# A change to a kernel

A Trainium2 kernel in raw Bass. Each change is traced through the code before it is run; then its result is given, and at the end why.

## The inputs

From the reference program:

~~~python
D_MODEL = 1024
BATCH = 1
SEQ = 256
DEPTH = 1
DEC_BATCH = 8
DEC_SEQ = 4
PAST_LEN = 2048
PAGE_SIZE = 128
GDN_HEADS = 8
GDN_DK = 128
GDN_DV = 128
GDN_CONV = 4
GDN_CHUNK = 64
QK_W = GDN_HEADS * GDN_DK
V_W = GDN_HEADS * GDN_DV
QKV_W = 2 * QK_W + V_W
CONF_DIM = D_MODEL
CONF_WIDTH = 31
MEM_LEN = 256
XA_HEADS = 4
XA_DH = D_MODEL // XA_HEADS
N_EXPERTS = 32
TOP_K = 4
D_FF = D_MODEL
SWIGLU_ALPHA = 1.702
SWIGLU_LIMIT = 7.0
SPLITS = (QKV_W, QKV_W + V_W, QKV_W + V_W + GDN_HEADS, QKV_W + V_W + 2 * GDN_HEADS,
          QKV_W + V_W + 2 * GDN_HEADS + 2 * CONF_DIM)
N_IN = SPLITS[-1] + 2 * D_MODEL
kernel_name = "hybrid_gdn_conformer_memxattn_moe_step"
~~~

The reference program's inputs, by name, type and shape:

~~~text
x_prompt: float32 [1, 256, 1024]
x_sample: float32 [8, 4, 1024]
mem_prompt: float32 [1, 256, 1024]
state_gdn: float32 [1, 8, 8, 128, 128]
state_gdn_conv: float32 [1, 8, 3, 3072]
state_conf_conv: float32 [1, 8, 30, 1024]
cache_mem_k: float32 [1, 8, 256, 4, 256]
cache_mem_v: float32 [1, 8, 256, 4, 256]
norm_mix: float32 [1, 1024]
w_in: float32 [1, 1024, 8208]
gdn_conv_w: float32 [1, 4, 3072]
gdn_a_log: float32 [1, 8]
gdn_dt_bias: float32 [1, 8]
gdn_norm: float32 [1, 128]
gdn_o: float32 [1, 1024, 1024]
conf_conv_w: float32 [1, 31, 1024]
conf_conv_b: float32 [1, 1024]
conf_ln_g: float32 [1, 1024]
conf_ln_b: float32 [1, 1024]
conf_pw2: float32 [1, 1024, 1024]
conf_pw2_b: float32 [1, 1024]
w_out: float32 [1, 1024, 1024]
norm_xa: float32 [1, 1024]
norm_mem: float32 [1, 1024]
xa_q: float32 [1, 1024, 1024]
xa_kv: float32 [1, 1024, 2048]
xa_o: float32 [1, 1024, 1024]
norm_ffn: float32 [1, 1024]
router_w: float32 [1, 1024, 32]
router_b: float32 [1, 32]
moe_w1: float32 [1, 32, 1024, 2048]
moe_b1: float32 [1, 32, 2048]
moe_w2: float32 [1, 32, 1024, 1024]
moe_b2: float32 [1, 32, 1024]
norm_final: float32 [1024]
~~~

## The kernel

This version passes the check below. Parts that the changes do not touch are left out, as marked.

~~~python
from contextlib import ExitStack
import concourse.bass as bass
from concourse import mybir
F32 = mybir.dt.float32
I32 = mybir.dt.int32
BF16 = mybir.dt.bfloat16
ALU = mybir.AluOpType
ACT = mybir.ActivationFunctionType
AX = mybir.AxisListType.X
P = 128
D = 1024
KC = D // P
SEQ, NB, DT = 256, 8, 4
NS = NB * DT
T = SEQ + NS
TT = (T + P - 1) // P
TROWS = [P, P, NS]
H = 8
# ... lines 19 to 30 left out
LEVELS = 7
# ... lines 32 to 34 left out
def build(nc, d):
    with ExitStack() as ctx:
        def sb(name, shape, dt=F32):
            return ctx.enter_context(nc.sbuf_tensor(name, shape, dt))
        def sem(name):
            return ctx.enter_context(nc.semaphore(name))
        bank = [ctx.enter_context(nc.psum_tensor(f"bank{i}", [P, 512], F32)) for i in range(8)]
        ident = sb("ident", [P, P])
        ones = sb("ones", [P, P])
        level_mask = sb("level_mask", [P, LEVELS, P])
        causal = sb("causal", [P, 2, P])
# ... lines 46 to 64 left out
        A_CV = A_Z + KC * T
        A_SA = A_CV + KC * CLEN
        A_SB = A_SA + KC * T
# ... lines 68 to 128 left out
        def wide(n):
            return ring[:, n % RING, :].rearrange("p (k n) -> p k n", k=2)
        w_here = [sem(f"w_here{i}") for i in range(RING)]
        w_free = sem("w_free")
        ld_x, ld_par, ld_conf, ld_gdn, ld_small = [sem(f"ld_{n}") for n in ("x", "par", "conf", "gdn", "small")]
        ld_mem, ld_state, masks_made, pads_made, tr_done, proj_done = [
            sem(n) for n in ["ld_mem", "ld_state", "masks_made", "pads_made", "tr_done", "proj_done"]]
        sq_made, sq_used, root_in, root_made, norm_made, act_self = [
            sem(n) for n in ["sq_made", "sq_used", "root_in", "root_made", "norm_made", "act_self"]]
        dve_self, pool_self, sig_made, acc_made, ab_done, ab_dve = [
            sem(n) for n in ["dve_self", "pool_self", "sig_made", "acc_made", "ab_done", "ab_dve"]]
        ab_act, g_pe, g_dve, g_act, g_pool, st_out = [
            sem(n) for n in ["ab_act", "g_pe", "g_dve", "g_act", "g_pool", "st_out"]]
        stores, conf_tail_made, gdn_tail_made, conf_s_made, conf_made, conv_made = [
            sem(n) for n in ["stores", "conf_tail_made", "gdn_tail_made", "conf_s_made", "conf_made", "conv_made"]]
        mean_done, mean_read, centred, scaled, silu_made, st_conf_rows = [
            sem(n) for n in ["mean_done", "mean_read", "centred", "scaled", "silu_made", "st_conf_rows"]]
        st_gdn_rows, l2_read, l2_root, gl_made, banks_clear, gc_done = [
            sem(n) for n in ["st_gdn_rows", "l2_read", "l2_root", "gl_made", "banks_clear", "gc_done"]]
        gc_read, unit_made, o_made, scores_done, max_made, exp_made = [
            sem(n) for n in ["gc_read", "unit_made", "o_made", "scores_done", "max_made", "exp_made"]]
        probs_made, pt_done, pt_made, xo_done, xo_made, s_scores = [
            sem(n) for n in ["probs_made", "pt_done", "pt_made", "xo_done", "xo_made", "s_scores"]]
        sT_made, v_used, logits_done, chosen_made, counts_done, rounds_made = [
            sem(n) for n in ["sT_made", "v_used", "logits_done", "chosen_made", "counts_done", "rounds_made"]]
        p_made, pg_made, xg_done, xg_evac, gate_made, sigm_made = [
            sem(n) for n in ["p_made", "pg_made", "xg_done", "xg_evac", "gate_made", "sigm_made"]]
        act_made, ysb_made, yt_done, ytok_evac, cg_done, cg_evac = [
            sem(n) for n in ["act_made", "ysb_made", "yt_done", "ytok_evac", "cg_done", "cg_evac"]]
        scat_done, scat_add, ex_self, ex_pe, ex_dve, ex_actv = [
            sem(n) for n in ["scat_done", "scat_add", "ex_self", "ex_pe", "ex_dve", "ex_actv"]]
        lo_made, hi_made, gates_made, gates_T_done, gates_T_made, b2_done = [
# ... lines 161 to 166 stand in the diff
        z_made, l2_done, l2_inv = [sem(n) for n in ["z_made", "l2_done", "l2_inv"]]
        tr_free = [sem(f"tr_free{i}") for i in range(2)]
        proj_free = [sem(f"proj_free{i}") for i in range(4)]
        def chain(eng, s):
            n = {}
            def link(ins, signal=None, value=None, wait=True, lag=0):
                to = s if signal is None else signal
                n[to.name] = n.get(to.name, 0) + 1
                ins.then_inc(to, 1)
                if wait:
# ... lines 177 to 226 left out
        w3 = TT * P
        G = {}
        for n, name in enumerate(["decay", "mt", "pt", "x", "y", "ct0"]):
            G[name] = hflat[:, n * w3:(n + 1) * w3].rearrange("p (a b) -> p a b", a=TT)
# ... lines 231 to 234 left out
        gl_wide, beta_wide = [SC_flat[:, w3 * i:w3 * (i + 1)].rearrange("p (a b) -> p a b", a=TT) for i in range(2)]
        for n, name in enumerate(["ct1", "kbg", "kd", "vb", "nwt", "qg", "eg", "xt"]):
            G[name] = at(A_CV + n * w3, TT, P)
        states = at(A_CV + 8 * w3, NB, P)
        rest = at(A_CV + 8 * w3 + NB * P, 368)
        assert 8 * w3 + NB * P + 368 <= KC * CLEN
# ... lines 241 to 243 left out
        vn_s = rest[0:NS, 160:288]
        k_last = rest[0:NS, 288:289]
        k_last_p = rest[0:NS, 292:324]
        s_one, vn0, vn1 = sg[:, 0, 0:P], sg[:, 0, P:2 * P], sg[:, 1, 0:P]
        s_fin = sg[:, 1, P:2 * P]
        small = at(A_SB + KC * T, 264)
        def small3(i):
            return small[:, i:i + 24].rearrange("p (t n) -> p t n", t=TT)
        ab = small[:, 0:48].rearrange("p (t n) -> p t n", t=TT)
        beta, gl, gc, kb_s, tmp_a, tmp_b = [small3(48 + 24 * i) for i in range(6)]
        ea = small[:, 192:200]
# ... lines 255 to 307 left out
        XDVE = {"onehot": 4, "xg": 9, "gate": 11, "act": 15, "cg": 16, "y": 18, "add": 19}
# ... lines 309 to 317 left out
        def flat3(ap):
            return ap.rearrange("p k n -> p (k n)")
        def load_rounds(eng, e):
            return (eng.value_load(rounds[0:1, 0, bass.ds(e, 1)], min_val=0, max_val=(T - 1) // CAP),
                    eng.value_load(rounds[0:1, 1, bass.ds(e, 1)], min_val=0, max_val=E * (T - 1) // CAP))
        def bank_rows(eng, n, rows):
            eng.wait_ge(tr_done, n + 1)
            return bank[4 + n % 2][0:rows, :]
# ... lines 326 to 335 stand in the diff
            return range(0, 1) if ab_ == "a" else range(1, TT if l == 1 else 2)
        def step(eng, s, steps, h, name):
            eng.wait_ge(s, len(steps) * h + steps.index(name) + 1)
        tile_cols = [slice(0, P), slice(P, 2 * P), slice(2 * P, T)]
        def piece_read(n):
            if n >= NP_XO:
                return proj_done, J_XO + 2 * (n - NP_XO) + 2
            if n >= NP_CACHE + NB:
# ... lines 344 to 353 left out
        def _(sp):
            for n, src in enumerate(pieces):
# ... lines 356 to 361 left out
                if n == N_HELD:
                    step(sp, g_pe, PE_STEPS, H - 1, "wide_out")
# ... lines 364 to 381 left out
        def _(pool):
            own = chain(pool, pool_self)
            own(pool.memset(ident[:, :], 0.0))
            own(pool.affine_select(out=ident[:, :], in_=ident[:, :], compare_op=ALU.not_equal, fill=1.0,
                                   base=0, pattern=[[-1, P]], channel_multiplier=1))
            own(pool.memset(ones[:, :], 1.0), masks_made)
            own(pool.memset(level_mask[:, :, :], 0.0))
            for l in range(LEVELS):
                s = 1 << l
                m = level_mask[:, l, :].rearrange("p (b h i) -> p b h i", h=2, i=s)[:, :, 1, :]
# ... lines 392 to 396 left out
            own(pool.memset(causal[:, :, :], 0.0))
            own(pool.memset(causal[:, 0, :], 1.0))
            own(pool.affine_select(out=causal[:, 0, :], in_=causal[:, 0, :], compare_op=ALU.is_ge, fill=0.0,
                                   base=0, pattern=[[1, P]], channel_multiplier=-1))
            own(pool.tensor_tensor(causal[0:NS, 1, 0:NS], level_mask[0:NS, 0, 0:NS], level_mask[0:NS, 1, 0:NS], ALU.add))
            own(pool.tensor_tensor(causal[0:NS, 1, 0:NS], causal[0:NS, 1, 0:NS], ident[0:NS, 0:NS], ALU.add))
# ... lines 403 to 413 left out
            own(pool.memset(small[:, :], 0.0), masks_made)
# ... lines 415 to 419 left out
            for j in range(CW):
# ... lines 421 to 428 left out
                for lo, hi, c0 in wj:
                    w = prm[:, c0:c0 + hi - lo].unsqueeze(2).unsqueeze(3).to_broadcast((P, hi - lo, NB, DT))
# ... lines 431 to 433 left out
                if j:
                    a = conf_acc.rearrange("p c b s -> p (c b s)")
                    t = conf_tmp.rearrange("p c b s -> p (c b s)")
                    own(pool.tensor_tensor(a, a, t, ALU.add), conf_s_made if j == CW - 1 else pool_self)
            for c in range(KC):
                pool.wait_ge(sig_made, KC + c + 1)
                job_left(pool, J_Z + c)
                own(pool.tensor_tensor(zs[:, c, :], zs[:, c, :], sg[:, c % 2, :], ALU.mult), z_made)
            def load_states(h):
                pool.dma_start(states, d["state_gdn"][0, :, h].rearrange("b k v -> k b v")).then_inc(ld_state, 16)
# ... lines 444 to 475 stand in the diff
                    pool.wait_ge(logits_done, 1)
                pool.wait_ge(w_here[w_slot(k)], w_count(k))
                w = ring[:, w_slot(k), :]
                pool.tensor_tensor(w_lo[k], w, high(w), ALU.subtract).then_inc(lo_made, 1)
        @block.tensor
        def _(pe):
            mm, tp = nc.tensor.matmul, nc.tensor.transpose
            tr = [0]
            def turn(srcs, rows=None, step_=None):
# ... lines 485 to 489 left out
                for src, r in srcs:
                    m_ = src.shape[1]
                    last = tp(bank[4 + n % 2][0:m_, c:c + r], src, ident[0:r, 0:r])
# ... lines 493 to 517 left out
            for kind, srcs, dst, shape in in_jobs:
                if kind not in seen_load:
                    pe.wait_ge(*loads[kind])
                    seen_load.add(kind)
# ... lines 522 to 574 left out
            for t in range(TT):
                last = mm(bank[7][:, 8 * t:8 * t + 8], causal[:, t // 2, :], gl[:, t, :], start=True, stop=True)
            last.then_inc(gc_done, 1)
            def tiles(b, lhsT, rhs, n=TT, small=True):
                for t in range(n):
                    r = P if t < 2 or not small else NS
                    last = mm(bank[b][0:r, P * t:P * t + r], lhsT(t), rhs(t), start=True, stop=True)
                return last
            r_ = lambda t: P if t < 2 else NS
# ... lines 584 to 595 stand in the diff
                    last = tp(bank[5][0:r_(t), P * t:P * (t + 1)], qkv[:, 2 * H + h, tile_cols[t]], ident[:, :])
# ... lines 597 to 610 stand in the diff
                    if l == 1:
                        A_("x0")
                    for c in "ab":
                        if l > 1:
                            D_(f"x{c}{l - 1}")
                        for t in chain_tiles(c, l):
                            last = mm(bank[Y_BANK[c]][:, P * t:P * (t + 1)], ct[:, t, :], G["x"][:, t, :], start=True, stop=True)
                        last.then_inc(g_pe, 1)
                    if l == 2:
                        D_("columns")
                        D_("xtb1")
                        mm(bank[5][:, 3 * P:3 * P + NS], G["kbg"][0:NS, 2, :], G["xt"][0:NS, 2, 0:NS], start=True, stop=True)
                        mm(bank[5][:, 0:NS], G["vb"][0:NS, 2, :], G["xt"][0:NS, 2, 0:NS],
                           start=True, stop=True).then_inc(g_pe, 1)
                    if l == 3:
                        D_("wq")
                        pe.wait_ge(ld_state, 16 * (h + 1))
                    if l in (3, 4):
                        for b in range(4 * (l - 3), 4 * (l - 2)):
                            last = mm(bank[4][:, 8 * b:8 * b + 8], states[:, b, :],
# ... lines 631 to 633 left out
                    if l == 5:
                        D_("vnT")
                        tp(bank[5][0:NS, P:2 * P], vnT_s, ident[:, :]).then_inc(g_pe, 1)
                    if l == 6:
                        D_("wide")
                        for i in range(2):
                            last = mm(bank[4 + i][:, :], G["kd"][0:NS, 2, :],
                                      v_wide[:, 4 * i:4 * i + 4, :].rearrange("p b n -> p (b n)"), start=True, stop=True)
# ... lines 642 to 647 stand in the diff
                            for t in chain_tiles(c, l):
                                mm(bank[X_BANK[c]][:, P * t:P * (t + 1)], G["xt"][:, t, :], G["y"][:, t, :], start=True, stop=True)
                        for t in chain_tiles(c, l):
                            last = mm(bank[Z_BANK[c]][:, P * t:P * (t + 1)], G["y"][:, t, :], G["xt"][:, t, :],
                                      start=True, stop=True)
                        last.then_inc(g_pe, 1)
                D_(f"xtb{LEVELS - 1}")
                mm(bank[6][:, 3 * P:4 * P], G["kbg"][:, 1, :], G["xt"][:, 1, :], start=True, stop=True).then_inc(g_pe, 1)
                mm(bank[7][:, 0:P], G["xt"][:, 0, :], G["vb"][:, 0, :], start=True, stop=True).then_inc(g_pe, 1)
                if h + 1 < H:
                    head_rows(h + 1)
                D_("vn0")
                mm(bank[7][:, P:2 * P], G["kd"][:, 0, :], vn0, start=True, stop=True).then_inc(g_pe, 1)
                if h + 1 < H:
                    head_scores(h + 1)
                A_("nwt")
                A_("s1")
                mm(bank[7][:, 2 * P:3 * P], G["xt"][:, 1, :], G["vb"][:, 1, :], start=True, stop=False)
                mm(bank[7][:, 2 * P:3 * P], G["nwt"][:, 1, :], s_one, start=False, stop=True).then_inc(g_pe, 1)
                D_("vn1")
                mm(bank[6][:, 0:P], vn0, G["pt"][:, 0, :], start=True, stop=True)
                mm(bank[6][:, P:2 * P], s_one, G["qg"][:, 1, :], start=True, stop=False)
# ... lines 670 to 679 stand in the diff
            project(J_O, NP_O, 4, lambda k: qkv[:, 2 * H + k, 0:T])
            job_left(pe, J_OUT - 4), job_left(pe, J_OUT - 3), job_left(pe, J_OUT - 2), job_left(pe, J_OUT - 1)
            project(J_OUT, NP_OUT, 4, lambda k: gate_a[:, k, :])
            pe.wait_ge(ld_mem, 16)
            for t in range(2):
                for half in range(2):
                    turn([(mem_rows[:, t, P * (4 * half + i):P * (4 * half + i + 1)], P) for i in range(4)])
            sum_squares(7, KC, ML)
# ... lines 688 to 719 left out
            def attend(u):
# ... lines 721 to 724 left out
                for m in range(2):
                    last = tp(bank[2 + u % 2][:, P * m:P * (m + 1)], probs[:, u % 2, P * m:P * (m + 1)], ident[:, :])
# ... lines 727 to 734 left out
            def turn_keys(b):
                piece(NP_CACHE + b)
                for t in range(2):
                    for half in range(2):
                        turn([(wide(NP_CACHE + b)[:, t, P * (4 * half + i):P * (4 * half + i + 1)], P) for i in range(4)])
# ... lines 740 to 760 left out
            for m in range(2):
                last = tp(bank[7][:, P * m:P * (m + 1)], probs[:, 0, P * m:P * (m + 1)], ident[:, :])
            last.then_inc(scores_done, 1)
            pe.wait_ge(probs_made, NU + 1)
            for m in range(2):
                last = tp(bank[6][:, P * m:P * (m + 1)], probs[:, 1, P * m:P * (m + 1)], ident[:, :])
# ... lines 767 to 796 left out
            for t in range(TT):
# ... lines 798 to 800 left out
                mm(bank[7][0:r, E * t:E * (t + 1)], causal[0:r, 0, 0:r], chosen[0:r, t, :], start=(t == 0), stop=True)
# ... lines 802 to 806 left out
            for t in range(TT):
                last = tp(bank[0][0:E, P * t:P * t + TROWS[t]], gates_[0:TROWS[t], t, :], ident[0:TROWS[t], 0:TROWS[t]])
# ... lines 809 to 851 left out
            def turn_gates(pg_, signal):
                for t in range(TT):
                    r = TROWS[t]
                    last = (tp if t else mm)(bank[5][0:CAP, P * t:P * t + r], pg_[0:r, t, :], ident[0:r, 0:r])
# ... lines 856 to 862 left out
            def extra(e, first):
                n, r0 = load_rounds(pe, e)
                with pe.If(n > 0):
                    with pe.Fori(0, n) as j:
# ... lines 867 to 880 left out
                        for c in range(KC):
                            if c >= 2:
                                pe.wait_ge(ex_dve, r * XD + XDVE["add"] + c - 2)
# ... lines 884 to 929 left out
        def _(act):
# ... lines 931 to 971 left out
            act.dma_start(rbias[:, :], d["router_b"].to_broadcast((P, E))).then_inc(ld_small, 16)
            act.dma_start(abias[:, 0, :], d["gdn_dt_bias"].to_broadcast((P, H))).then_inc(ld_small, 16)
            act.dma_start(abias[:, 1, :], d["gdn_a_log"].to_broadcast((P, H))).then_inc(ld_small, 16)
# ... lines 975 to 1043 left out
            own(A(beta, ab[:, :, H:2 * H], ACT.Sigmoid), ab_act)
            own(A(tmp_a, tmp_a, ACT.Exp, scale=-1.0))
            own(A(ea, abias[:, 1, :], ACT.Exp))
# ... lines 1047 to 1049 left out
                    squares(lambda k: qkv[:, n, 0:T], 1)
                root[0] += 1
                act.wait_ge(root_in, root[0])
                A(SC[0:count, 2, :], SC[0:count, 2, :], ACT.Sqrt).then_inc(root_made, 1)
            act.wait_ge(conv_made, QC)
            l2(0, 2 * H)
            act.wait_ge(gc_read, 1)
            own(A(tmp_a, gc, ACT.Exp), ab_act)
            for h in range(H):
# ... lines 1059 to 1070 stand in the diff
                    for c in "ab":
                        t_ = chain_tiles(c, l)
                        P_(f"y{c}{l}")
                        A(flat("y")[:, P * t_[0]:P * (t_[-1] + 1)], bank[Y_BANK[c]][:, P * t_[0]:P * (t_[-1] + 1)],
                          ACT.Copy).then_inc(g_act, 1)
                    if l == 2:
                        P_("w_s")
                        A(flat("nwt")[:, SEQ:T], bank[5][:, 3 * P:3 * P + NS], ACT.Copy, scale=-1.0).then_inc(g_act, 1)
                    if l == 4:
                        P_("sample")
                        A(w_q_s.rearrange("p b i s -> p (b i s)"), bank[4][:, 0:64], ACT.Copy).then_inc(g_act, 1)
                P_("w")
# ... lines 1083 to 1089 stand in the diff
            act.wait_ge(tr_free[0], 17)
            act.wait_ge(tr_free[1], 17)
            squares(lambda k: memT[:, k, :], KC, ML)
            take_root(ML)
            for j in range(J_OUT + 4, J_OUT + 8):
                job_left(act, j)
            squares(lambda k: xT[:, k, :])
            take_root()
# ... lines 1098 to 1113 left out
            for u in range(2 * XH + 1):
                if u < 2 * XH:
# ... lines 1116 to 1118 left out
                    own(A(probs[:, u % 2, :], bank[u % 2][:, 0:ML], ACT.Exp, bias=stat[:, u:u + 1], scale=sc,
# ... lines 1120 to 1136 left out
            own(A(probs[:, 1, :], bank[7][:, 0:ML], ACT.Exp, bias=stat[:, u:u + 1], scale=sc,
# ... lines 1138 to 1150 left out
            own(A(gates_, gates_, ACT.Exp), exp_made)
# ... lines 1152 to 1211 left out
            act.wait_ge(st_out, 16 * H)
            act.wait_ge(st_prompt, 16 * H)
        @block.vector
        def _(dve):
            own = chain(dve, dve_self)
            V = nc.vector
            tt, ts, stt, cp = V.tensor_tensor, V.tensor_scalar, V.scalar_tensor_tensor, V.tensor_copy
            sq, root, norm = [0], [0], [0]
            def norm_root(b, scale, eps, n=KC, cols_=T):
# ... lines 1221 to 1223 left out
                ts(SC[:, 2, 0:cols_], bank[b][:, 0:cols_], scale, eps, ALU.mult, ALU.add).then_inc(root_in, 1)
# ... lines 1225 to 1233 left out
            def read_bank(n, dst, shape, rows=P, w=512):
                dve.wait_ge(tr_done, n + 1)
                own(cp(dst, view(4 + n % 2, rows, w, shape)), tr_free[n % 2], n // 2 + 1)
# ... lines 1237 to 1239 left out
            for c in range(KC):
# ... lines 1241 to 1248 left out
                own(cp(conf_tail[:, c, 0:CM], cvx[:, c, SEQ:CM + SEQ]), proj_free[(j + 2) % 4], (j + 2) // 4 + 1)
                own(cp(s4(conf_tail[:, c, CM:CM + NS]), conf_new(c)), conf_tail_made)
            for c in range(0, KC, 2):
                pair = [(c + i, bank[6 + i][:, 0:SEQ]) for i in range(2)]
                for k, acc in pair:
                    own(ts(acc, cvx[:, k, 0:SEQ], conf_w(0, k), vec("conf_conv_b", k), ALU.mult, ALU.add), lag=1)
                for j in range(1, CW):
                    for k, acc in pair:
                        own(stt(acc, cvx[:, k, j:j + SEQ], conf_w(j, k), acc, ALU.mult, ALU.add), lag=1)
                for k, acc in pair:
                    own(cp(cvx[:, k, 0:SEQ], acc))
            dve.wait_ge(conf_s_made, 1)
            for c in range(KC):
                own(ts(s4(cvx[:, c, SEQ:T]), conf_acc[:, c], vec("conf_conv_b", c), None, ALU.add), conf_made)
            dve.wait_ge(mean_done, 1)
            own(ts(SC[:, 2, :], bank[6][:, 0:T], 1.0 / D, None, ALU.mult), mean_read)
            for k in range(KC):
                own(tt(cvx[:, k, 0:T], cvx[:, k, 0:T], SC[:, 2, :], ALU.subtract), centred, wait=False)
            norm_root(6, 1.0 / D, 1e-5)
            def silu(k):
# ... lines 1269 to 1271 left out
                own(stt(cvx[:, k, 0:T], cvx[:, k, 0:T], vec("conf_ln_b", k), sg[:, k % 2, :], ALU.add, ALU.mult),
                    silu_made if k < KC - 1 else norm_made, norm[0] if k == KC - 1 else None, wait=(k == KC - 1))
            for k in range(KC):
                own(stt(cvx[:, k, 0:T], cvx[:, k, 0:T], vec("conf_ln_g", k), SC[:, 2, :], ALU.mult, ALU.mult), scaled,
                    wait=False)
# ... lines 1277 to 1284 left out
            def gate_conf(c):
                j = J_PW2 + c
                job_ready(dve, j)
                own(stt(gate_b[:, c, :], proj_bank(j), vec("conf_pw2_b", c), gate_b[:, c, :], ALU.add, ALU.mult),
                    proj_free[j % 4], j // 4 + 1)
            for c in range(QC):
                acc = bank[6 + c % 2][:, 0:SEQ]
                acs = s4(bank[6 + c % 2][:, SEQ:T])
                own(ts(acc, qkv[:, c, 0:SEQ], gdn_w(0, c), None, ALU.mult), lag=1)
                own(ts(acs, gdn_hist[:, c, :, 0:DT], gdn_w(0, c), None, ALU.mult), lag=1)
                for i in range(1, GC):
                    own(stt(acc, qkv[:, c, i:i + SEQ], gdn_w(i, c), acc, ALU.mult, ALU.add), lag=1)
                    if i < GC - 1:
                        own(stt(acs, gdn_hist[:, c, :, i:i + DT], gdn_w(i, c), acs, ALU.mult, ALU.add), lag=1)
                    else:
                        own(stt(acs, gdn_hist[:, c, :, i:i + DT], gdn_w(i, c), acs, ALU.mult, ALU.add), acc_made, wait=False)
# ... lines 1301 to 1304 left out
                if c == QC - KC:
                    dve.wait_ge(ab_done, 1)
                    dve.wait_ge(masks_made, 2)
                    own(cp(ab[:, 0:2, :].rearrange("p t n -> p (t n)"), bank[4][:, 0:32]))
                    own(cp(ab[0:NS, 2, :], bank[4][0:NS, 32:48]))
                    own(tt(tmp_b, ab[:, :, 0:H], abias[:, 0:1, :].to_broadcast((P, TT, H)), ALU.add))
# ... lines 1311 to 1313 left out
            def l2(n0, count, scale, eps, spread_to):
                sq[0] += count
                root[0] += 1
                for r, f in spread_to:
                    own(ts(row_sel[0:count, r, :], ident[0:count, r].unsqueeze(2).to_broadcast((count, r.stop - r.start, P)),
                           f, None, ALU.mult))
                dve.wait_ge(sq_used, sq[0])
                ts(SC[0:count, 2, :], bank[6][0:count, 0:T], scale, eps, ALU.mult, ALU.add).then_inc(root_in, 1)
# ... lines 1322 to 1324 left out
            for n in range(2 * H):
                dve.wait_ge(l2_done, n + 1)
                own(tt(qkv[:, n, 0:T], qkv[:, n, 0:T], bank[4 + n % 2][:, 0:T], ALU.mult), l2_read, wait=False)
            for b in (2, 3):
                last = own(V.memset(bank[b][:, 2 * P:3 * P], 0.0), banks_clear if b == 3 else dve_self)
            dve.wait_ge(ab_act, 2)
            own(stt(tmp_b, tmp_b, 0.0, tmp_a, ALU.max, ALU.add))
            own(stt(gl, tmp_b, -1.0, ea.unsqueeze(1).to_broadcast((P, TT, H)), ALU.mult, ALU.mult), gl_made)
            dve.wait_ge(gc_done, 1)
            own(cp(gc, bank[7][:, 0:24].rearrange("p (t n) -> p t n", t=TT)), gc_read)
            dve.wait_ge(ab_act, 3)
# ... lines 1336 to 1367 stand in the diff
                        s_ = slice(P * t_[0], P * (t_[-1] + 1))
                        P_(f"z{c}{l}")
                        if l < LEVELS - 1:
                            own(tt(fl("x")[:, s_], fl("x")[:, s_], bank[X_BANK[c]][:, s_], ALU.subtract),
# ... lines 1372 to 1377 stand in the diff
                        A_("nwt_s")
                        own(cp(w_q[:, :, 0, :], s4(fl("nwt")[:, SEQ:T])), g_dve)
                    if l == 4:
                        A_("ws")
                        own(tt(s4(vnT_s), s4(bank[5][:, 0:NS]), w_q_s[:, :, 0, :], ALU.add), g_dve)
                    if l == 5:
                        P_("vnt")
                        own(cp(vn_s, bank[5][0:NS, P:2 * P]), g_dve)
                        own(tt(v_wide, vn_s.unsqueeze(1).to_broadcast((NS, NB, P)),
# ... lines 1387 to 1404 stand in the diff
            l2(2 * H, H, 1.0 / P, 1e-6, ((slice(0, H), 1.0),))
            for n in range(H):
                m = 2 * H + n
                dve.wait_ge(l2_done, m + 1)
                own(stt(qkv[:, m, 0:T], qkv[:, m, 0:T], vec("gdn_norm", 0), bank[4 + n % 2][:, 0:T], ALU.mult, ALU.mult),
                    l2_read)
                own(tt(qkv[:, m, 0:T], qkv[:, m, 0:T], zs[:, n, :], ALU.mult), o_made, wait=False)
            for c in range(KC):
# ... lines 1413 to 1415 left out
                own(tt(gate_a[:, c, :], gate_a[:, c, :], gate_b[:, c, :], ALU.add), proj_free[j % 4], j // 4 + 1)
            def residual(j0):
                for c in range(KC):
                    j = j0 + c
                    job_ready(dve, j)
                    own(tt(xT[:, c, :], xT[:, c, :], proj_bank(j), ALU.add), proj_free[j % 4], j // 4 + 1)
# ... lines 1422 to 1427 left out
            def row_max(u, b):
                own(V.tensor_reduce(stat[:, 32 + u:33 + u], bank[b][:, 0:ML], AX, ALU.max))
                own(ts(stat[:, u:u + 1], stat[:, 32 + u:33 + u], -sc, None, ALU.mult), max_made)
            def divide(u, p_):
                dve.wait_ge(exp_made, u + 1)
                own(V.reciprocal(stat[:, 16 + u:17 + u], stat[:, 16 + u:17 + u]))
                own(ts(probs[:, p_, :], probs[:, p_, :], stat[:, 16 + u:17 + u], None, ALU.mult), probs_made)
            def values_low(b):
# ... lines 1436 to 1439 left out
                tt(v_lo[b % 2], ring[:, n % RING, :], high(ring[:, n % RING, :]), ALU.subtract).then_inc(v_lo_made, 1)
            NU = 2 * XH
            for u in range(NU + 1):
# ... lines 1443 to 1450 left out
                if u:
# ... lines 1452 to 1456 left out
                    own(cp(probsT[:, v % 2], bank[2 + v % 2][:, 0:ML].rearrange("p (m n) -> p m n", m=2)), pt_made)
# ... lines 1458 to 1464 left out
            own(cp(pT_hi, pT_sum))
            own(tt(pT_lo, pT_sum, pT_hi, ALU.subtract), pt_made)
# ... lines 1467 to 1470 left out
            for i in (0, 2, 4):
                r = TROWS[i // 2]
                dve.wait_ge(tr_done, 70 + i + 1)
                own(cp(tok_hi[0:r, i // 2, 0:512], bank[4 + i % 2][0:r, :]))
                own(tt(tok_lo[0:r, i // 2, 0:512], bank[4 + i % 2][0:r, :], tok_hi[0:r, i // 2, 0:512], ALU.subtract),
                    tr_free[0], (70 + i) // 2 + 1)
                dve.wait_ge(hi_made, i // 2 + 1)
                own(tt(tok_lo[0:r, i // 2, 512:D], bank[5][0:r, :], tok_hi[0:r, i // 2, 512:D], ALU.subtract),
# ... lines 1479 to 1483 left out
            for t in range(TT):
                r = TROWS[t]
                own(tt(logits[0:r, t, :], bank[6][0:r, E * t:E * (t + 1)], rbias[0:r, :], ALU.add))
                own(V.max(top[0:r, t, :], logits[0:r, t, :]))
            fourth = top[:, :, TOPK - 1:TOPK].to_broadcast((P, TT, E))
            first_ = top[:, :, 0:1].to_broadcast((P, TT, E))
            own(tt(chosen, logits, fourth, ALU.is_gt))
            own(tt(run_a, logits, fourth, ALU.is_equal))
            own(cp(ties, run_a))
            own(V.tensor_reduce(need, chosen, AX, ALU.add))
            own(ts(need, need, -1.0, float(TOPK), ALU.mult, ALU.add))
            def running(a, b, n, rows):
                s = 1
                while s < n:
                    own(cp(b[rows, :, 0:s], a[rows, :, 0:s]))
                    own(tt(b[rows, :, s:n], a[rows, :, s:n], a[rows, :, 0:n - s], ALU.add))
# ... lines 1500 to 1503 left out
            own(tt(run, run, need.unsqueeze(2).to_broadcast((P, TT, E)), ALU.is_le))
            own(tt(run, run, ties, ALU.mult))
            own(tt(chosen, chosen, run, ALU.add), chosen_made)
            own(tt(gates_, logits, first_, ALU.subtract), max_made)
            dve.wait_ge(exp_made, NU + 2)
            own(tt(gates_, gates_, chosen, ALU.mult))
            own(V.tensor_reduce(need, gates_, AX, ALU.add))
            own(V.reciprocal(need, need))
            own(tt(gates_, gates_, need.unsqueeze(2).to_broadcast((P, TT, E)), ALU.mult), gates_made)
            dve.wait_ge(gates_T_done, 1)
            own(cp(gates_T, bank[0][0:E, 0:T]), gates_T_made)
# ... lines 1515 to 1518 left out
            for t in range(TT):
                r = TROWS[t]
                own(tt(place[0:r, t, :], bank[7][0:r, E * t:E * (t + 1)], chosen[0:r, t, :], ALU.mult))
                own(ts(place[0:r, t, :], place[0:r, t, :], -1.0, None, ALU.add))
            cnt = bank[7][0:1, E * TT:E * (TT + 1)]
            own(ts(rounds_f[:, 0, :], cnt, float(CAP), None, ALU.is_gt))
            for j in range(2, (T - 1) // CAP + 1):
                own(stt(rounds_f[:, 0, :], cnt, float(CAP * j), rounds_f[:, 0, :], ALU.is_gt, ALU.add))
            own(cp(rounds_f[:, 1, :], rounds_f[:, 0, :]))
            r_ = running(rounds_f[:, 1:2, :], rounds_f[:, 2:3, :], E, slice(0, 1))
            own(tt(rounds_f[:, 3:4, :], r_, rounds_f[:, 0:1, :], ALU.subtract))
            own(cp(rounds[:, 0, :], rounds_f[:, 0, :]))
            own(cp(rounds[:, 1, :], rounds_f[:, 3, :]), rounds_made)
            for c in range(KC):
                dve.wait_ge(b2_done, c + 1)
                own(tt(xT[:, c, :], xT[:, c, :], bank[4 + c % 2][:, 0:T], ALU.add), b2_added)
            def one_hot(dst, place_, t):
                r = TROWS[t]
                return ts(dst[0:r, t, :], slot_id[0:r, :], place_(t, r), None, ALU.is_equal)
            def gate_hot(dst, place_, e, t):
                r = TROWS[t]
                return ts(dst[0:r, t, :], slot_id[0:r, :], place_(t, r), gates_[0:r, t, bass.ds(e, 1)],
                          ALU.is_equal, ALU.mult)
            def bias1(e, lin):
                return prm[:, bass.ds(e * 16 + (B1O + 8 * lin), 8)].unsqueeze(2).to_broadcast((P, FC, CAP))
            def swiglu(e, link, first_sig, sig_wait, act_out, last_sig):
                hb = lambda i: bank[1 + i][:, 0:FC * CAP].rearrange("p (f n) -> p f n", f=FC)
                g3, l3 = gate_.rearrange("p (f n) -> p f n", f=FC), lin_.rearrange("p (f n) -> p f n", f=FC)
                link(tt(g3, hb(0), bias1(e, 0), ALU.add))
                link(ts(gate_, gate_, 7.0, None, ALU.min), first_sig)
                link(tt(l3, hb(1), bias1(e, 1), ALU.add))
                link(ts(lin_, lin_, 7.0, -7.0, ALU.min, ALU.max))
                link(stt(lin_, lin_, 1.0, gate_, ALU.add, ALU.mult))
                sig_wait()
                link(tt(act_out.rearrange("p f n -> p (f n)"), lin_, sig_, ALU.mult), last_sig)
            def low(e, k):
                w = ring[:, w_slot(k), :]
                dve.wait_ge(w_here[w_slot(k)], e * 16 + w_count(k))
                tt(w_lo[k], w, high(w), ALU.subtract).then_inc(lo_made, 1)
            def extra(e, first):
                n, r0 = load_rounds(dve, e)
                with dve.If(n > 0):
                    pc = lambda t, r: ex_place[0:r, t:t + 1]
                    c0 = [0]
                    with dve.Fori(0, n) as j:
# ... lines 1564 to 1568 left out
                        link(ts(ex_place, place[:, :, bass.ds(e, 1)].rearrange("p t o -> p (t o)"),
                                ex_off[:, bass.ds(e, 1)], None, ALU.subtract))
# ... lines 1571 to 1575 left out
                        link(ts(ex_off[:, bass.ds(e, 1)], ex_off[:, bass.ds(e, 1)], float(CAP), None, ALU.add))
                        dve.wait_ge(ex_pe, r * XP + XPE["gather"])
                        link(cp(flat3(ex_xg_hi), bank[0][:, 0:KC * CAP]))
# ... lines 1579 to 1583 left out
                        link(tt(ex_cg_lo, bank[5][0:CAP, 0:T], ex_cg_hi, ALU.subtract))
                        dve.wait_ge(ex_actv, r * XA + XACT["y"])
                        for i in range(2):
                            c_ = slice(512 * i, 512 * i + 512)
                            link(tt(ex_y_lo[:, c_], bank[3 * i][0:CAP, :], ex_y_hi[:, c_], ALU.subtract))
                        assert c0[0] == XDVE["y"]
                        for c in range(KC):
                            dve.wait_ge(ex_pe, r * XP + XPE["scatter"] + c)
                            link(tt(xT[:, c, :], xT[:, c, :], bank[4 + c % 2][:, 0:T], ALU.add))
# ... lines 1593 to 1599 left out
            def y_low(e):
                dve.wait_ge(yhi_evac, e)
                for i in range(2):
                    c_ = slice(512 * i, 512 * i + 512)
                    last = tt(y_lo[:, c_], bank[6 + i][0:CAP, :], y_hi[:, c_], ALU.subtract)
                last.then_inc(ylo_made, 1)
            def cg_low(e):
                dve.wait_ge(cg_evac, e)
                tt(cg_lo, bank[5][0:CAP, 0:T], cg_hi, ALU.subtract).then_inc(cgl_made, 1)
            def add_in(e):
                for c in range(KC):
                    dve.wait_ge(scat_done, e * 8 - 8 + (c + 1))
                    tt(xT[:, c, :], xT[:, c, :], bank[4 + c % 2][:, 0:T], ALU.add).then_inc(scat_add, 1)
            def expert(e, first, last_one, at_):
# ... lines 1614 to 1637 left out
                if not last_one:
                    dve.wait_ge(xg_done, e + 2)
                    cp(flat3(xg_hi), bank[0][:, 0:KC * CAP]).then_inc(xg_evac, 1)
# ... lines 1641 to 1646 left out
            for t in range(TT):
                ins = one_hot(onehot, lambda t, r: place[0:r, t, 0:1], t)
                own(ins, p_made if t == 2 else dve_self)
            dve.wait_ge(xg_done, 1)
            own(cp(flat3(xg_hi), bank[0][:, 0:KC * CAP]), xg_evac)
# ... lines 1652 to 1664 left out
            for i in (0, 2, 4):
                r = TROWS[i // 2]
                dve.wait_ge(tr_done, 76 + i + 1)
                own(cp(y_rows[0:r, i // 2, 0:512], bank[4 + i % 2][0:r, :]), tr_free[0], (76 + i) // 2 + 1)
# ... lines 1669 to 1690 left out
~~~

## The check

Each version is built for the chip and then run in the instruction-level simulator with its race detector on. The run must end, and the outputs must be finite and agree with the reference within bounds. A version can fail by a data race, a semaphore race, a deadlock, NaN or inf, wrong values, a read of memory that it has not written, or a refusal by the build. The simulator fills memory that was never written with NaN and refuses most reads of bytes that still belong to an earlier tile. The race detector takes semaphore waits and drains, with what follows from them, as order. Queue order serves between TensorE's matmuls and transposes, except in the row-tile case below; on another engine it does not order a compute instruction's write after an earlier compute instruction's read, whatever the distance. It also counts as data races, when nothing orders them, two engines on one PSUM bank and 32-partition quadrant, reads included; two matmuls from different row tiles of one tiling mode into one bank and quadrant; and two Pool instructions in which different Q7 cores both read or both write the same 16 partitions, the cores being counted from each operand's start partition. A wait on an engine's compute instruction covers its earlier compute instructions. Most reads of SBUF or PSUM bytes last written under another tensor's name are refused, padding included.

## Change 1, to the kernel above

~~~diff
--- before.py
+++ after.py
@@ -161,6 +161,7 @@
             sem(n) for n in ["lo_made", "hi_made", "gates_made", "gates_T_done", "gates_T_made", "b2_done"]]
         b2_added, ld_b2, xlo_evac, yhi_evac, ylo_made, cgl_made = [
             sem(n) for n in ["b2_added", "ld_b2", "xlo_evac", "yhi_evac", "ylo_made", "cgl_made"]]
+        scores_rows, decay_in, decay_exp, xt_start = [sem(n) for n in ["scores_rows", "decay_in", "decay_exp", "xt_start"]]
         rows_done, kv_turned, spread_made, decayed_states, st_prompt = [
             sem(n) for n in ["rows_done", "kv_turned", "spread_made", "decayed_states", "st_prompt"]]
         v_lo_made = sem("v_lo_made")
@@ -326,10 +327,10 @@
         PE_STEPS = (["turned", "ya1", "yb1", "za1", "zb1", "ya2", "yb2", "w_s", "za2", "zb2", "ya3", "yb3", "za3", "zb3",
                      "ya4", "yb4", "sample", "za4", "zb4", "ya5", "yb5", "vnt", "za5", "zb5", "ya6", "yb6", "wide_out",
                      "za6", "zb6", "w", "vn0", "s1", "vn1", "out"])
-        DVE_STEPS = (["decay_in", "decayed", "xt0", "columns", "xa1", "xta1", "xb1", "xtb1", "xa2", "xta2", "xb2", "xtb2",
+        DVE_STEPS = (["pt", "xa1", "xta1", "xb1", "xtb1", "columns", "xa2", "xta2", "xb2", "xtb2",
                       "wq", "xa3", "xta3", "xb3", "xtb3", "xa4", "xta4", "xb4", "xtb4", "vnT", "xa5", "xta5", "xb5",
-                      "xtb5", "vn_s", "wide", "xta6", "xtb6", "vn0", "vn1", "states", "head"])
-        ACT_STEPS = (["eg", "exp", "x0", "ya1", "yb1", "ya2", "yb2", "nwt_s", "ya3", "yb3", "ya4", "yb4", "ws",
+                      "xtb5", "vn_s", "wide", "xta6", "xtb6", "vn0", "vn1", "head", "states"])
+        ACT_STEPS = (["eg", "x0", "ya1", "yb1", "ya2", "yb2", "nwt_s", "ya3", "yb3", "ya4", "yb4", "ws",
                       "ya5", "yb5", "ya6", "yb6", "nwt", "s1"])
         Y_BANK, X_BANK, Z_BANK = {"a": 7, "b": 0}, {"a": 6, "b": 1}, {"a": 2, "b": 3}
         def chain_tiles(ab_, l):
@@ -444,32 +445,36 @@
             def spread(h):
                 own(pool.tensor_copy(gl_wide, gl[:, :, h:h + 1].to_broadcast((P, TT, P))))
                 own(pool.tensor_copy(beta_wide, beta[:, :, h:h + 1].to_broadcast((P, TT, P))), spread_made)
+            def states_out(h):
+                step(pool, g_dve, DVE_STEPS, h, "head")
+                pool.dma_start(d["out_state_p"][0, 0, h], s_fin).then_inc(st_prompt, 16)
+                step(pool, g_dve, DVE_STEPS, h, "states")
+                pool.dma_start(d["out_state_s"][0, :, h].rearrange("b k v -> k b v"), states).then_inc(st_out, 16)
             pool.wait_ge(ab_act, 1)
             pool.wait_ge(gl_made, 1)
             pool.wait_ge(l2_read, 2 * H)
             spread(0)
             load_states(0)
             for h in range(H):
-                step(pool, g_dve, DVE_STEPS, h, "xt0")
+                pool.wait_ge(xt_start, h + 1)
                 for l in range(1, LEVELS):
+                    if l == 3 and h:
+                        states_out(h - 1)
                     if l >= 3:
                         step(pool, g_pe, PE_STEPS, h, f"yb{l - 2}")
                     n = TT if l == 1 else 2
                     ct = G["ct0"] if l % 2 else G["ct1"]
                     m = level_mask[:, l:l + 1, :].to_broadcast((P, n, P))
                     own(pool.tensor_tensor(ct[:, 0:n, :], G["mt"][:, 0:n, :], m, ALU.mult), g_pool)
+                    if l == 3 and h:
+                        pool.wait_ge(st_out, 16 * h)
+                        load_states(h)
                 step(pool, g_pe, PE_STEPS, h, "sample")
                 own(pool.tensor_tensor(states, states, G["eg"][:, 2, DT - 1:NS:DT].unsqueeze(2).to_broadcast((P, NB, P)),
                                        ALU.mult), decayed_states)
                 if h + 1 < H:
                     spread(h + 1)
-                step(pool, g_dve, DVE_STEPS, h, "states")
-                pool.dma_start(d["out_state_s"][0, :, h].rearrange("b k v -> k b v"), states).then_inc(st_out, 16)
-                step(pool, g_dve, DVE_STEPS, h, "head")
-                pool.dma_start(d["out_state_p"][0, 0, h], s_fin).then_inc(st_prompt, 16)
-                pool.wait_ge(st_out, 16 * (h + 1))
-                if h + 1 < H:
-                    load_states(h + 1)
+            states_out(H - 1)
             pool.wait_ge(proj_done, J_XO + 8)
             for k in range(KC):
                 if k == W_LO_ARENA:
@@ -584,12 +589,12 @@
             def head_rows(h):
                 pe.wait_ge(spread_made, h + 1)
                 tiles(0, lambda t: gl_wide[:, t, :], lambda t: causal[:, t // 2, :], small=False)
-                tiles(1, lambda t: beta_wide[:, t, :], lambda t: ident[:, :], small=False)
+                tiles(1, lambda t: beta_wide[:, t, :], lambda t: ident[:, :], small=False).then_inc(rows_done, 1)
             def head_scores(h):
                 q_ = lambda t: qkv[:, h, tile_cols[t]]
                 k_ = lambda t: qkv[:, H + h, tile_cols[t]]
                 tiles(2, k_, k_)
-                tiles(3, k_, q_).then_inc(rows_done, 1)
+                tiles(3, k_, q_).then_inc(scores_rows, 1)
             def head_columns(h):
                 for t in range(TT):
                     tp(bank[4][0:r_(t), P * t:P * (t + 1)], qkv[:, H + h, tile_cols[t]], ident[:, :])
@@ -597,14 +602,18 @@
                 last.then_inc(kv_turned, 1)
             head_rows(0)
             head_scores(0)
-            head_columns(0)
             for h in range(H):
                 D_ = lambda name: step(pe, g_dve, DVE_STEPS, h, name)
                 A_ = lambda name: step(pe, g_act, ACT_STEPS, h, name)
-                D_("xt0")
+                if h:
+                    step(pe, g_dve, DVE_STEPS, h - 1, "head")
+                pe.wait_ge(xt_start, h + 1)
                 for t in range(TT):
                     last = tp(bank[6][:, P * t:P * (t + 1)], G["xt"][:, t, :], ident[:, :])
                 last.then_inc(g_pe, 1)
+                if h:
+                    step(pe, g_dve, DVE_STEPS, h - 1, "states")
+                head_columns(h)
                 for l in range(1, LEVELS):
                     ct = G["ct0"] if l % 2 else G["ct1"]
                     pe.wait_ge(g_pool, (LEVELS - 1) * h + l)
@@ -642,6 +651,8 @@
                         last.then_inc(g_pe, 1)
                     for c in "ab":
                         A_(f"y{c}{l}")
+                        if l == 1:
+                            D_("pt")
                         if l > 1:
                             D_(f"xt{c}{l - 1}")
                         if l < LEVELS - 1:
@@ -670,10 +681,7 @@
                 mm(bank[6][:, P:2 * P], vn1, G["pt"][:, 1, :], start=False, stop=True)
                 mm(bank[6][:, 2 * P:2 * P + NS], vn_s, G["pt"][0:NS, 2, 0:NS], start=True, stop=True)
                 mm(bank[7][:, 3 * P:4 * P], G["kd"][:, 1, :], vn1, start=True, stop=True).then_inc(g_pe, 1)
-                D_("states")
-                if h + 1 < H:
-                    head_columns(h + 1)
-                D_("head")
+            step(pe, g_dve, DVE_STEPS, H - 1, "states")
             l2_sums(H)
             l2_spread(2 * H, H)
             pe.wait_ge(o_made, H)
@@ -1059,12 +1067,11 @@
                 D_ = lambda name: step(act, g_dve, DVE_STEPS, h, name)
                 P_ = lambda name: step(act, g_pe, PE_STEPS, h, name)
                 flat = lambda n_: G[n_].rearrange("p a b -> p (a b)")
-                act.wait_ge(rows_done, h + 1)
+                act.wait_ge(decay_in, h + 1)
+                A(flat("decay"), flat("decay"), ACT.Exp).then_inc(decay_exp, 1)
                 if h:
-                    step(act, g_dve, DVE_STEPS, h - 1, "head")
+                    step(act, g_dve, DVE_STEPS, h - 1, "states")
                 A(flat("eg"), bank[0][:, 0:w3], ACT.Exp).then_inc(g_act, 1)
-                D_("decay_in")
-                A(flat("decay"), flat("decay"), ACT.Exp).then_inc(g_act, 1)
                 P_("turned")
                 A(flat("x"), bank[6][:, 0:w3], ACT.Copy).then_inc(g_act, 1)
                 for l in range(1, LEVELS):
@@ -1083,7 +1090,7 @@
                 A(flat("nwt")[:, P:2 * P], bank[6][:, 3 * P:4 * P], ACT.Copy, scale=-1.0).then_inc(g_act, 1)
                 P_("s1")
                 A(s_one, bank[7][:, P:2 * P], ACT.Copy).then_inc(g_act, 1)
-            step(act, g_dve, DVE_STEPS, H - 1, "head")
+            step(act, g_dve, DVE_STEPS, H - 1, "states")
             l2(2 * H, H)
             act.wait_ge(proj_done, J_OUT)
             act.dma_start(mem_rows[:, :, :], d["mem_prompt"][0].rearrange("(t p) n -> p t n", p=P)).then_inc(ld_mem, 16)
@@ -1336,32 +1343,40 @@
             own(tt(kb_s, tmp_a, beta, ALU.mult))
             def tile_rows(t):
                 return slice(0, P if t < 2 else NS)
+            fl = lambda n_: G[n_].rearrange("p a b -> p (a b)")
+            def decay_start(h):
+                dve.wait_ge(rows_done, h + 1)
+                for t in range(TT):
+                    last = ts(G["decay"][:, t, :], bank[0][:, P * t:P * (t + 1)], gc[:, t, h:h + 1], 0.0, ALU.subtract, ALU.min)
+                own(last, decay_in)
+            def key_products(h):
+                dve.wait_ge(scores_rows, h + 1)
+                own(cp(fl("mt"), bank[2][:, 0:w3]))
+                own(tt(fl("mt"), bank[1][:, 0:w3], fl("mt"), ALU.mult))
+            def inverse_start(h):
+                dve.wait_ge(decay_exp, h + 1)
+                own(tt(fl("mt"), fl("mt"), fl("decay"), ALU.mult))
+                own(tt(G["ct0"], G["mt"], level_mask[:, 0:1, :].to_broadcast((P, TT, P)), ALU.mult))
+                own(tt(G["xt"], ident[:, :].unsqueeze(1).to_broadcast((P, TT, P)), G["ct0"], ALU.subtract), xt_start)
+            def columns(h, t):
+                r = tile_rows(t)
+                kd_s = G["decay"][:, t, P - 1:P] if t < 2 else k_last
+                kt, vt = bank[4][r, P * t:P * (t + 1)], bank[5][r, P * t:P * (t + 1)]
+                ts(G["kbg"][r, t, :], kt, kb_s[r, t, h:h + 1], None, ALU.mult)
+                ts(G["kd"][r, t, :], kt, kd_s, None, ALU.mult)
+                return ts(G["vb"][r, t, :], vt, beta[r, t, h:h + 1], None, ALU.mult)
+            decay_start(0)
+            key_products(0)
+            inverse_start(0)
             for h in range(H):
                 P_ = lambda name: step(dve, g_pe, PE_STEPS, h, name)
                 A_ = lambda name: step(dve, g_act, ACT_STEPS, h, name)
-                A_("eg")
-                for t in range(TT):
-                    own(ts(G["decay"][:, t, :], bank[0][:, P * t:P * (t + 1)], gc[:, t, h:h + 1], 0.0,
-                           ALU.subtract, ALU.min), g_dve if t == 2 else dve_self)
-                A_("exp")
-                own(tt(G["decay"][:, 0:2, :], G["decay"][:, 0:2, :], causal[:, 0:1, :].to_broadcast((P, 2, P)), ALU.mult))
-                own(tt(G["decay"][:, 2, :], G["decay"][:, 2, :], causal[:, 1, :], ALU.mult), g_dve)
-                fl = lambda n_: G[n_].rearrange("p a b -> p (a b)")
-                own(tt(fl("mt"), bank[2][:, 0:w3], fl("decay"), ALU.mult))
-                own(tt(fl("mt"), bank[1][:, 0:w3], fl("mt"), ALU.mult))
-                own(tt(fl("pt"), bank[3][:, 0:w3], fl("decay"), ALU.mult))
-                own(tt(G["ct0"], G["mt"], level_mask[:, 0:1, :].to_broadcast((P, TT, P)), ALU.mult))
-                own(tt(G["xt"], ident[:, :].unsqueeze(1).to_broadcast((P, TT, P)), G["ct0"], ALU.subtract), g_dve)
+                own(tt(G["decay"][:, 0:2, :], G["decay"][:, 0:2, :], causal[:, 0:1, :].to_broadcast((P, 2, P)), ALU.mult),
+                    wait=False)
+                own(tt(G["decay"][:, 2, :], G["decay"][:, 2, :], causal[:, 1, :], ALU.mult))
+                own(tt(fl("pt"), bank[3][:, 0:w3], fl("decay"), ALU.mult), g_dve, wait=False)
                 own(tt(k_last_p, G["decay"][0:NS, 2, 0:NS], last_of[:, :], ALU.mult))
                 own(V.tensor_reduce(k_last, k_last_p, AX, ALU.add))
-                dve.wait_ge(kv_turned, h + 1)
-                for t in range(TT):
-                    r = tile_rows(t)
-                    kd_s = G["decay"][:, t, P - 1:P] if t < 2 else k_last
-                    kt, vt = bank[4][r, P * t:P * (t + 1)], bank[5][r, P * t:P * (t + 1)]
-                    own(ts(G["kbg"][r, t, :], kt, kb_s[r, t, h:h + 1], None, ALU.mult))
-                    own(ts(G["kd"][r, t, :], kt, kd_s, None, ALU.mult))
-                    own(ts(G["vb"][r, t, :], vt, beta[r, t, h:h + 1], None, ALU.mult), g_dve if t == 2 else dve_self)
                 for l in range(1, LEVELS):
                     for c in "ab":
                         t_ = chain_tiles(c, l)
@@ -1372,6 +1387,11 @@
                                 g_dve, wait=False)
                         own(tt(fl("xt")[:, s_], fl("xt")[:, s_], bank[Z_BANK[c]][:, s_], ALU.subtract),
                             g_dve, wait=False)
+                    if l == 1:
+                        dve.wait_ge(kv_turned, h + 1)
+                        own(columns(h, 2), g_dve, wait=False)
+                    if l in (2, 3):
+                        own(columns(h, l - 2), wait=False)
                     if l == 2:
                         own(tt(fl("qg")[:, 0:T], qkv[:, h, 0:T], fl("eg")[:, 0:T], ALU.mult))
                         own(cp(w_q[:, :, 1, :], s4(fl("qg")[:, SEQ:T])))
@@ -1387,18 +1407,23 @@
                                batch_of[:, :].unsqueeze(2).to_broadcast((NS, NB, P)), ALU.mult), g_dve)
                 P_("vn0")
                 own(cp(vn0, bank[7][:, 0:P]), g_dve)
+                if h + 1 < H:
+                    decay_start(h + 1)
+                    key_products(h + 1)
                 P_("vn1")
                 own(cp(vn1, bank[7][:, 2 * P:3 * P]), g_dve)
-                dve.wait_ge(decayed_states, h + 1)
-                for i in range(2):
-                    s_ = states[:, 4 * i:4 * i + 4, :].rearrange("p b n -> p (b n)")
-                    own(tt(s_, s_, bank[4 + i][:, :], ALU.add), g_dve if i else dve_self)
+                if h + 1 < H:
+                    inverse_start(h + 1)
                 P_("out")
                 own(cp(qkv[:, 2 * H + h, 0:SEQ], bank[6][:, 0:SEQ]))
                 own(tt(s4(qkv[:, 2 * H + h, SEQ:T]), s4(bank[6][:, SEQ:T]), w_q_s[:, :, 1, :], ALU.add))
                 if h:
                     dve.wait_ge(st_prompt, 16 * h)
                 own(stt(s_fin, s_one, G["eg"][:, 1, P - 1:P], bank[7][:, 3 * P:4 * P], ALU.mult, ALU.add), g_dve)
+                dve.wait_ge(decayed_states, h + 1)
+                for i in range(2):
+                    s_ = states[:, 4 * i:4 * i + 4, :].rearrange("p b n -> p (b n)")
+                    own(tt(s_, s_, bank[4 + i][:, :], ALU.add), g_dve if i else dve_self)
             dve.wait_ge(st_out, 16 * H)
             dve.wait_ge(st_prompt, 16 * H)
             dve.wait_ge(z_made, KC)
~~~

### Trace

1. The diff in order.
 - Four semaphores are added: scores_rows, decay_in, decay_exp, xt_start.
 - DVE_STEPS is renamed and reordered ("pt" first, "columns" after "xtb1", "head" before "states"), and ACT_STEPS loses "exp".
 - Pool waits on xt_start. State stores move to l = 3 of the next head through states_out, and load_states(h) follows them.
 - PE: rows_done moves to head_rows and scores_rows marks head_scores. head_columns(h), into banks 4 and 5, moves after the turn in bank 6. D_("pt") is added.
 - ACT: the Exp of decay comes first, then eg from bank 0.
 - DVE: decay_start, key_products, inverse_start and columns are split out. Column tile 2 is made at l = 1, tile 0 at l = 2 and tile 1 at l = 3. Head h+1's start is interleaved with head h's tail, and states come last.

2. Do the step lists match the increments? DVE g_dve per head: pt; xa1, xta1, xb1, xtb1; columns; the four of l = 2; wq; the four of l = 3; the four of l = 4; vnT; the four of l = 5; vn_s, wide; xta6, xtb6; vn0, vn1; head (`s_fin`); states (`if i`). decay_in and xt_start are other semaphores, so nothing shifts. ACT: eg, x0, ya1 and onward; its Exp uses decay_exp. Both lists match.

3. Can the new order hang? For head 1, DVE issues decay_start after "vn0" and needs rows_done = 2. PE issues head_rows(1) before D_("vn0"), so it arrives. ACT waits decay_in = 2 after its s1 copy, and DVE asks for decay_exp = 2 after vn1, which needs only that copy. DVE "states" of head 0 needs decayed_states = 1, given by Pool after "sample". Pool's states_out(0) stands at head 1, l = 3, before ct3; head and states of head 0 need nothing from Pool's head 1. PE's ld_state wait of 32 follows D_("wq") and is met by load_states(1). At the end states_out(7) is called outside the loop. No cycle shows.

4. Is bank 0 shared by ACT and DVE? DVE reads it in decay_start and increments decay_in; ACT waits `decay_in, h + 1` before both Exps. PE rewrites bank 0 for yb1 after A_("x0"), which covers eg. Closed by those waits. Bank 3 is read for pt, and zb1 is behind D_("pt"). Bank 2 is read by key_products before xt_start, on which PE waits.

5. Do the early writes for head h+1 hit live data? decay and mt are written after P_("vn0"). mt's Pool readers produced ct up to l = 6, which PE waited for before ya6, so they are done. ct0's last PE reader is l = 5. xt is rewritten after P_("vn1"), whose increment stands on the matmul after `G["xt"][:, 1, :]`. pt is rewritten after P_("out") of the previous head. All close.

6. Now the columns. head_columns(0) puts key transposes in bank 4 and value transposes in bank 5, tile t at columns 128t to 128t+127. Formerly "columns" was signalled after all three tiles had been read. Now it is signalled after `columns(h, 2)` alone. What does PE write after it? At l = 2, after D_("columns") and D_("xtb1"): `mm(bank[5][:, 3 * P:3 * P + NS], ...)` and `mm(bank[5][:, 0:NS], G["vb"][0:NS, 2, :], ...)`, signalling w_s. Columns 0 to 31 of bank 5 belong to the value tile t = 0.

7. When does DVE read tile 0? `own(columns(h, l - 2), wait=False)` for l = 2 stands after the loop over "ab", so after P_("zb2"). PE signals zb2 after w_s. The read therefore always follows the overwrite, and `G["vb"][:, 0, 0:32]` takes sample-path products instead of values of prompt tile 0. It feeds vn0 through `mm(bank[7][:, 0:P], G["xt"][:, 0, :], G["vb"][:, 0, :])`. This is finite and wrong on every schedule, in head 0 already.

8. Who else is on bank 5 then? ACT at l = 2, after its yb2 copy: P_("w_s"), then `A(flat("nwt")[:, SEQ:T], bank[5][:, 3 * P:3 * P + NS], ...)`, all 128 partitions. Is this ordered with DVE's read of `bank[5][r, 0:P]` for tile 0? DVE's last waits before it are P_("za2") and P_("zb2"). PE's z steps wait on A_("ya2") and A_("yb2"), both before ACT's nwt_s copy, and on DVE's own xta1/xtb1. DVE's A_("nwt_s") comes after columns, just before the w_q copy. In the other direction ACT waits only on w_s. So an ACT read and a DVE read of bank 5, all four quadrants, are unordered. The Trainium skill's PSUM page says that two different engines on one bank and quadrant collide even when both read, at disjoint columns too.

9. Is tile 1 at l = 3 any better? columns(h, 1) reads `bank[4][r, P:2P]` after the xtb3 instruction, with wait=False. PE at l = 4 waits D_("xa3") and D_("xb3") before ya4 and yb4, then writes `bank[4][:, 8b:8b+8]` for b = 4 to 7. D_("xta3") and D_("xtb3") stand only in the z part behind it, and even xtb3 precedes the columns instruction. A PE write and a DVE read of bank 4 therefore have no order either, a second bank conflict. For tile 0 in bank 4, PE's l = 3 write is behind D_("wq"), which follows columns(h, 0); that one closes.

10. Weighing. Steps 8 and 9 give unordered accesses in head 0, found by the race detector as the simulation passes them, whatever the timing. The overwritten values of step 7 would show only when the outputs are compared at the end. No build fault is visible, since the new operands keep the shapes and memories of the old ones. The forecast is a data race first, on PSUM bank 5 between ACT's nwt_s copy and DVE's tile 0 columns, with wrong values lying behind it.

Verdict before the run: it fails with a data race (chance of passing: 3 in 100).

### Result

The version failed with a data race.

~~~text
PsumBankConflict: PSUM bank conflict (core 0): DVE READ(bank5) and the earlier Activation READ(bank5) both use PSUM bank 5, partitions 0-31, and nothing orders them: the earlier instruction is Activation instruction #261 and engine DVE is only synchronized with Activation instructions through #260.
Prior Instruction I-9446 : ACT Activation wait:S[g_pe]>=8 out=[dt.float32@arena_set+11656:[[19200, 128], [1, 32]]] in=[dt.float32@bank5_set+384:[[512, 128], [1, 32]], 0, -1, 0] func=ActivationFunctionType.Copy  update:S[g_act]++1
Current Instruction I-11585 : DVE TensorScalarPtr out=[dt.float32@arena_set+11016:[[19200, 128], [1, 128]]] in=[dt.float32@bank5_set:[[512, 128], [1, 128]], dt.float32@arena_set+18984:[[19200, 128], [1, 1]]] op0=AluOpType.mult reverse0=False op1=AluOpType.bypass reverse1=False apply_transpose=False is_tensor_scalar_addr=False is_scalar_tensor_tensor=False is_tensor_tensor_scan=False negate_second_output=False  update:S[dve_self]++1
~~~

## Trying a fix

Step 8 found this fault. Activation #261 is ACT's `nwt_s` copy at `bank5_set+384`, released by `g_pe` 8, "w_s"; the DVE read at `bank5_set` is tile 0's value read in `columns(h, 0)`, ordered only through #260. Steps 7 and 9 hold too, so every column read has to precede the "columns" signal.

~~~diff
--- before.py
+++ after.py
@@ -1390,7 +1390,7 @@
                     if l == 1:
                         dve.wait_ge(kv_turned, h + 1)
+                        columns(h, 0)
+                        columns(h, 1)
                         own(columns(h, 2), g_dve, wait=False)
-                    if l in (2, 3):
-                        own(columns(h, l - 2), wait=False)
                     if l == 2:
                         own(tt(fl("qg")[:, 0:T], qkv[:, h, 0:T], fl("eg")[:, 0:T], ALU.mult))
~~~

One `g_dve` increment still stands for "columns", now on the last of nine reads, so the step list keeps its count. PE waits for it before w_s in bank 5, and ACT's copy follows w_s; bank 4's writes come later still, behind "wq". All inputs, `k_last` included, are ready at l = 1. `kv_turned` depends on nothing new, so no hang appears. The remaining risk is a second fault in the early start of the next head, perhaps over left-out aliases. Chance of passing: 84 in 100.

The patched version passed the check.

The pass confirms that the banks are ordered and the values agree; the patched version was not run on a chip. It cures the fault, giving up the spread of the columns over l = 2 and 3. The cause's "every column read has to precede" is too strong: tile 0's bank 4 reads were already closed by D_("wq"). That the bank 4 part was needed was not tested alone.

## Why change 1 failed

The deciding rule is the check's, shared by the Trainium skill's PSUM page: two engines on one bank and 32-partition quadrant collide, reads and disjoint columns included. Before the change "columns" was signalled after all three tiles had been read, so PE's w_s, and ACT's copy behind it, came later. A chip is harmed too: `mm(bank[5][:, 0:NS], ...)` overwrites value columns 0 to 31 before the late read on every schedule (wrong values, not compared in a run), and the page reports that colliding reads mostly get wrong data.

The trace in hindsight. Step 8 decided it, and the message confirms it. The failing run ended before its outputs could show step 7's overwritten values and before step 9's conflict on bank 4, but both follow from printed lines. The patched version has neither, since all tiles are read before "columns" is signalled. Its pass also bears out steps 2 to 5 under the checker: the step lists agree, nothing hangs, and the early writes for the next head are ordered.

To carry over. When reads of a PSUM bank are spread over later loop trips while their completion signal stays on the first part, check every later access by another engine to that bank and quadrant that the signal releases, directly or through other waits, reads and disjoint columns included.
